# A change to a kernel

A Trainium2 kernel in raw Bass. Each change is traced through the code before it is run; then its result is given, and at the end why.

## The inputs

From the reference program:

~~~python
D_MODEL = 1024
BATCH = 1
SEQ = 512
DEPTH = 2
NSA_HEADS = 8
NSA_KV_HEADS = 2
NSA_GROUP = NSA_HEADS // NSA_KV_HEADS
HEAD_DIM = 64
ROPE_DIMS = HEAD_DIM // 4
ROPE_THETA = 500000.0
CMP_BLOCK = 32
CMP_STRIDE = 16
CMP_HIDDEN = 2 * HEAD_DIM
SLC_BLOCK = 64
SLC_TOPK = 16
WINDOW = 512
Q_BLOCK = 128
SLC_Q_CHUNK = 32
NSA_WIDTH = NSA_HEADS * HEAD_DIM
KV_WIDTH = NSA_KV_HEADS * HEAD_DIM
S5_WIDTH = 256
S5_GROUP_CH = 16
S5_GROUPS = S5_WIDTH // S5_GROUP_CH
S5_STATE = 64
N_BRANCHES = 2
N_EXPERT_GROUPS = 4
EXPERTS_PER_GROUP = 8
N_EXPERTS = N_EXPERT_GROUPS * EXPERTS_PER_GROUP
EXPERT_TOP_K = 2
EXPERT_FF = 512
MOE_BLOCK = 128
RMS_EPS = 1e-6
NEG_BIG = -1e30
IN_COLS = NSA_WIDTH + 6 * KV_WIDTH + 3 * NSA_HEADS + S5_WIDTH + N_BRANCHES * D_MODEL
kernel_name = 'hybrid_nsa_s5_hiermoe_trunk'
~~~

The reference program's inputs, by name, type and shape:

~~~text
x: float32 [1, 512, 1024]
positions: int32 [1, 512]
norm_mix: float32 [2, 1024]
norm_ffn: float32 [2, 1024]
w_in: float32 [2, 1024, 3608]
q_gain: float32 [2, 64]
k_gain: float32 [2, 64]
cmp_k_pos: float32 [2, 32, 64]
cmp_k_w1: float32 [2, 2048, 128]
cmp_k_w2: float32 [2, 128, 64]
cmp_v_pos: float32 [2, 32, 64]
cmp_v_w1: float32 [2, 2048, 128]
cmp_v_w2: float32 [2, 128, 64]
s5_a_re: float32 [2, 16, 64]
s5_a_im: float32 [2, 16, 64]
s5_log_dt: float32 [2, 16]
s5_b_re: float32 [2, 16, 64, 16]
s5_b_im: float32 [2, 16, 64, 16]
s5_c_re: float32 [2, 16, 16, 64]
s5_c_im: float32 [2, 16, 16, 64]
s5_d: float32 [2, 256]
s5_glu: float32 [2, 256, 512]
proj_nsa: float32 [2, 512, 1024]
proj_s5: float32 [2, 256, 1024]
w_out: float32 [2, 1024, 1024]
router_group: float32 [2, 1024, 4]
router_group_bias: float32 [2, 4]
router_expert: float32 [2, 1024, 32]
router_expert_bias: float32 [2, 32]
expert_gate: float32 [2, 32, 1024, 512]
expert_up: float32 [2, 32, 1024, 512]
expert_down: float32 [2, 32, 512, 1024]
~~~

## The kernel

This version passes the check below. Parts that the changes do not touch are left out, as marked.

~~~python
from contextlib import ExitStack
import itertools
import numpy as np
import concourse.bass as bass
from concourse import mybir
F32 = mybir.dt.float32
I32 = mybir.dt.int32
BF16 = mybir.dt.bfloat16
ALU = mybir.AluOpType
ACT = mybir.ActivationFunctionType
AX = mybir.AxisListType
P = 128
D = 1024
S = 512
NT = S // P
KD = D // P
DEPTH = 2
HEADS = 8
KVH = 2
GRP = HEADS // KVH
DH = 64
HALF = 8
NCMP = 31
CSTR = 16
CBLK = 32
NST = 8
SCH = 16
S5L = 4
S5J = S // S5L
CH = 2 * SCH
NE = 32
FF = 512
KF = FF // P
CAP = 64
NROOT = 16
PAIRS = NE // 2
NR = 4 + NE
EPS = 1e-6
BIG = 1e30
SCALE = DH ** -0.5
C_Q, C_KC, C_KS, C_G, C_U, C_GA, C_GS = 0, 512, 768, 1280, 1304, 1560, 2584
CW = 256
TWO_PI = 2 * np.pi
PI_1 = 6.28125
PI_2 = float(np.float32(np.float64(int((TWO_PI - PI_1) * 2 ** 21)) / 2 ** 21))
PI_3 = float(np.float32(TWO_PI - PI_1 - PI_2))
PI_MAX = 3.1415925
ROUND = 12582912.0
GATES = [0, 1, 2, 3, 8, 9, 10, 11, 12, 13, 14, 15, 4, 5, 6, 7]
CHUNKS = ([("w_in", C_Q, KD, CW), ("w_in", C_Q + CW, KD, CW), ("w_in", C_KS, KD, CW), ("w_in", C_U, KD, CW),
           ("w_in", C_KC, KD, CW)]
          + [("w_in", C_GA + CW * (g // 2), KD, CW) for g in GATES[::2]]
          + [("proj_s5", 0, 2, D), ("proj_nsa", 0, 4, 512), ("proj_nsa", 512, 4, 512)])
NRING = 4
KEEP = (4, 3, 6)
RING_AT = [0, 1, 2] + [3, 3] + [(c + 2) % NRING for c in range(5, len(CHUNKS))]
def chunk_before(c):
    return max((i for i in range(c) if RING_AT[i] == RING_AT[c]), default=None)
TOKS = [[("tok", c, t) for c in range(2, 6)] for t in range(NT)]
GROUPS = TOKS[0] + TOKS[1] + [("u", 0), ("u", 1)] + TOKS[2] + [("kc", 0), ("vc", 0)] + TOKS[3]
GROUPS += [x for t in range(NT) for x in (("tq", t), ("tk", t))]
GROUPS += [("hid", 0), ("hid", 1), ("cmp", 0), ("cmp", 1), ("tkc", 0)]
GIDX = {g: i for i, g in enumerate(GROUPS)}
NBANK = 3
S5B = 3
FB = 7
# ... lines 67 to 81 stand in the diff
FILL_STEP = fill_steps()
GATE_S5_AT = FILL_STEP[FIDX[("z", 3)]] // 2 + 1
def fills_ending(step):
    return [i for i in range(FILLED, len(FILL)) if FILL_STEP[i] == step]
def key_tiles(unit):
    qt, gp, br = unit
    return 1 if br == CMPB else qt + 1
def head_cols(i):
    return slice((NCMP + 1) * i, (NCMP + 1) * (i + 1))
def first_tr(n):
    return sum(key_tiles(u) for u in UNITS[:n])
def copied(n, kt):
    return sum((key_tiles(u) + 1 - kt % 2) // 2 for u in UNITS[:n]) + kt // 2 + 1
def trunk(nc, a, out):
    with ExitStack() as ctx:
        def sb(name, shape, dt=F32):
            return ctx.enter_context(nc.sbuf_tensor(name, shape, dt))
        sems = {"mix": [], "exp": []}
        def sem(name, part="mix"):
            s = ctx.enter_context(nc.semaphore(name))
            if part:
                sems[part].append(s)
            return s
        x = sb("x", [P, NT, D])
        h = sb("h", [P, NT, D])
        hT = sb("hT", [P, KD, S])
        raw = h
        mergedT = hT
        spare_slot = sb("spare_slot", [P, KD * FF])
        KB = 256
        arena = sb("arena", [P, 130 * KB])
        decay = sb("decay", [P, NST])
        def view(at_kb, *shape):
            n = int(np.prod(shape))
            v = arena[:, int(at_kb * KB):int(at_kb * KB) + n]
            names = "abcd"[:len(shape)]
            if len(shape) == 1:
                return v
            return v.rearrange(f"p ({' '.join(names)}) -> p {' '.join(names)}", **dict(zip(names, shape)))
        slots = [spare_slot] + [view(k, KD * FF) for k in (114, 0, 16, 32, 48)] + [h.rearrange("p t d -> p (t d)")]
        slots += [view(k, KD * FF) for k in (64, 80)] + [hT.rearrange("p k s -> p (k s)")]
        NSLOT = len(slots)
        BODY = 8
        LOADS = 6 * BODY
        KINDS = ("gate", "up", "down")
        def uses(s):
            return len(range(s, LOADS, NSLOT))
        def last_load(s):
            return s + NSLOT * (uses(s) - 1)
        def slot_of(i):
            return slots[i % LOADS % NSLOT].rearrange("p (k n) -> p k n", k=KF if KINDS[i % 6 // 2] == "down" else KD)
        def by_halves(i, last):
            return i < 2 or (last and i >= LOADS - 4)
        def half_of(i):
            return slot_of(i).rearrange("p (e k) n -> p e k n", e=2)
        squares = view(100, D)
        xg = view(96, KD, 2 * CAP)
        xrow = view(100, D + NROOT)
        hid = view(104.25, FF)
        actT = view(106.25, KF, P)
        yslot = view(110, D)
        ytok = [slots[8 + t // 2].rearrange("p (t k d) -> p t k d", t=2, k=2)[:, t % 2] for t in (2, 3, 0, 1)]
        share = spare_slot[:, 0:NT * P].rearrange("p (t c) -> p t c", t=NT)
        share_b = spare_slot[:, NT * P:2 * NT * P].rearrange("p (t c) -> p t c", t=NT)
        diag = spare_slot[:, 3 * NT * P:3 * NT * P + 2 * P].rearrange("p (k c) -> p k c", k=2)
        shareT = spare_slot[:, 2 * NT * P:3 * NT * P].rearrange("p (t c) -> p t c", t=NT)
        ring = [view(8 * i, KD * CW) for i in range(NRING)]
        gates = view(32, 16, S)
        qT = view(64, GRP, S)
        kT = view(72, 2, S)
        w_last = view(64, KD, CW + 24)
        k2 = view(76, 2, KVH + 1, S // 2)
        w1 = view(82, 2, 16, P)
        prob = view(76, 2, GRP, S)
        pT = view(92, 4, S)
        oT = view(100, GRP, S)
        lb = view(100, 2, NST, S5L, CH)
        qn = [view(126 + 2 * t, 512) for t in range(2)] + [view(100 + 2 * t, 512) for t in range(2)]
        s5x = view(100, 2, NST, S5J)
        s5in = view(32, 2, NST, P)
# ... lines 162 to 194 left out
        before = h[:, 2, 0:P]
# ... lines 196 to 290 left out
        states_ready = sem("states_ready")
# ... lines 292 to 294 left out
        fill_done = sem("fill_done")
        fill_evac = sem("fill_evac")
# ... lines 297 to 359 left out
        dve_chain = sem("dve_chain")
# ... lines 361 to 402 left out
        def _(pool):
# ... lines 404 to 416 left out
            step(pool.affine_select(out=ident[:, :], in_=ident[:, :], compare_op=ALU.not_equal, fill=1.0,
                                    base=0, pattern=[[-1, P]], channel_multiplier=1))
            step(pool.affine_select(out=causal[:, :], in_=causal[:, :], compare_op=ALU.is_ge, fill=BIG,
                                    base=0, pattern=[[-1, P]], channel_multiplier=1))
            step(pool.affine_select(out=before[:, :], in_=before[:, :], compare_op=ALU.is_gt, fill=0.0,
                                    base=0, pattern=[[1, P]], channel_multiplier=-1))
            step(pool.affine_select(out=cmpmask[:, :, :], in_=cmpmask[:, :, :], compare_op=ALU.is_ge, fill=BIG,
                                    base=-(CBLK - 1), pattern=[[P, NT], [-CSTR, NCMP + 1]], channel_multiplier=1))
            step(pool.affine_select(out=some[:, :], in_=some[:, :], compare_op=ALU.is_ge, fill=0.0,
# ... lines 426 to 604 left out
                sp.wait_ge(x_tile[t], 16 * (DEPTH + 1))
                sp.dma_start(out[0][P * t:P * t + P, :], x[:, t, :]).then_inc(out_sem, 16)
            sp.wait_ge(out_sem, 16 * NT)
        N_S5_IN = 16 * (2 + 2 + 2 + 2 + 1)
        def ring_count(c):
            return sum(16 * HEADS if CHUNKS[i][0] == "proj_nsa" else 16 for i in range(c + 1) if RING_AT[i] == RING_AT[c])
        @block.tensor
        def _(pe):
            def chunk(c):
                pe.wait_ge(ring_in[RING_AT[c]], ring_count(c))
                return ring[RING_AT[c]].rearrange("p (k n) -> p k n", k=CHUNKS[c][2])
            def turn(t):
                pe.wait_ge(norm["mix", "h"], t + 1)
                for q in range(2):
                    i = 2 * t + q
                    if i >= 4:
                        pe.wait_ge(norm["mix", "hT"], i - 3)
                    for k in range(4):
                        m = pe.transpose(bank[:, 4 + i % 4, P * k:P * k + P],
                                         h[:, t, P * (4 * q + k):P * (4 * q + k) + P], ident[:, :])
                    m.then_inc(norm["mix", "tr"], 1)
            def mm(dst, pairs, tap=None):
                for i, (w, m) in enumerate(pairs):
                    r = pe.matmul(dst, w, m, start=(i == 0), stop=(i == len(pairs) - 1))
                    if tap is not None and i >= len(pairs) - 4:
                        s5_step(("s5k", tap + i - (len(pairs) - 4)))
                return r
            filled = [0, 0]
            def fill(n, one_group=False):
                for left in range(n, 0, -1):
                    i, k = filled
                    if i == len(FILL):
                        return 0
                    if one_group and k == 0 and left < n:
                        return left
                    kind, m = FILL[i]
                    if k == 0 and i:
                        pe.wait_ge(fill_evac, i)
                    if kind == "gate":
                        w = chunk(5 + GATES.index(m) // 2)
                        lhs, rhs = w[:, k, P * (m % 2):P * (m % 2) + P], hT[:, k, :]
                    else:
                        pe.wait_ge(gelu_done, 2)
                        lhs, rhs = w_glu[:, k, P * m:P * m + P], gT[:, k, :]
                    last = k == FLEN[i] - 1
                    r = pe.matmul(bank[:, FB, :], lhs, rhs, start=(k == 0), stop=last)
                    if last:
                        r.then_inc(fill_done, 1)
                    filled[:] = [i + 1, 0] if last else [i, k + 1]
                return 0
            def group(g, tap=None):
                i = GIDX[g]
                if i >= NBANK:
                    pe.wait_ge(pj_evac, i - NBANK + 1)
                b = bank[:, i % NBANK, :]
                kind = g[0]
                if kind == "tok" and g[1] == 2:
                    pe.wait_ge(norm["mix", "hT"], 2 * g[2] + 2)
                if kind == "u":
                    w = chunk(3)
                    r = mm(b, [(w[:, k, P * g[1]:P * g[1] + P], hT[:, k, :]) for k in range(KD)])
                elif kind in ("kc", "vc"):
                    w = chunk(4)
                    o = P * (kind == "vc")
                    r = mm(b, [(w[:, k, o:o + P], hT[:, k, :]) for k in range(KD)], tap)
                elif kind == "tok" and g[1] == 5:
                    pe.wait_ge(last_in, 16)
                    r = mm(b[:, 0:CW + 24], [(hT[:, k, P * g[2]:P * g[2] + P], w_last[:, k, :]) for k in range(KD)])
                elif kind == "tok":
                    w = chunk(g[1] - 2)
                    r = mm(b[:, 0:CW], [(hT[:, k, P * g[2]:P * g[2] + P], w[:, k, :]) for k in range(KD)], tap)
                elif kind == "hid":
                    pe.wait_ge(mix_in, N_MIX_IN)
                    pe.wait_ge(pj_evac, i)
                    pe.wait_ge(cpos_ready, 2)
                    n = KVH + 1
                    for m in range(CSTR):
                        for c in range(2):
                            r = pe.matmul(bank[:, (i + c) % NBANK, 0:n * NCMP].rearrange("p (h c) -> p h c", h=n),
                                          w1[:, c, m, :], k2[:, c, :, m:m + CSTR // 2 * (NCMP - 1) + 1:CSTR // 2],
# ... lines 685 to 692 stand in the diff
                    pe.wait_ge(pj_evac, GIDX[("hid", g[1])] + 1)
                    if g[1] == 0:
                        for hh in range(KVH):
                            r = mm(b[0:NCMP, DH * hh:DH * hh + DH],
                                   [(gcmp[:, 0, NCMP * hh:NCMP * hh + NCMP], w2[:, 0, :])])
                    else:
                        for i in range(4):
                            hh = i % 2
                            r = mm(b[head_cols(i), 0:DH][0:NCMP],
                                   [(gcmp[:, 1, NCMP * hh:NCMP * hh + NCMP], w2[:, 1, :])])
                elif kind == "tq":
                    t = g[1]
                    pe.wait_ge(qk_ready, t + 1)
                    for k in range(GRP):
                        r = pe.transpose(b[:, P * k:P * k + P], qn[t][:, P * k:P * k + P], ident[:, :])
                elif kind == "tk":
                    t = g[1]
                    for k in range(2):
                        o = 512 + 256 * k
                        r = pe.transpose(b[:, P * k:P * k + P], raw[:, t, o:o + P], ident[:, :])
                elif kind == "tkc":
                    pe.wait_ge(kcn_ready, 1)
                    r = pe.transpose(b[:, 0:NCMP], kcn[0:NCMP, :], ident[0:NCMP, 0:NCMP])
                r.then_inc(pj_done, 1)
            def s5_step(g):
                kind = g[0]
                if kind == "s5c":
                    pe.wait_ge(c_placed, 2)
                    for i in range(2):
                        for k in range(2):
                            c = P * (2 * i + k)
                            r = pe.transpose(bank[:, S5B, c:c + P], scm[:, i, k, :], ident[:, :])
                    r.then_inc(s5_tr, 1)
                elif kind == "s5l":
                    pe.wait_ge(lb_ready, 1)
                    pe.wait_ge(s5_mat, 2)
                    for i in range(2):
                        for k in range(2):
                            for j in range(4):
                                r = pe.transpose(bank[:, S5B + 2 * i + k, P * j:P * j + P],
                                                 lb[:, i, 4 * k + j, :, :].rearrange("p a b -> p (a b)"), ident[:, :])
                            r.then_inc(s5_tr, 1)
                elif kind == "s5k":
                    t = g[1]
                    if t == 0:
                        pe.wait_ge(s5_mat, 3)
                    for i in range(2):
                        r = pe.matmul(bank[:, S5B, CH * t:CH * t + CH],
                                      lb[:, i, t, :, :].rearrange("p a b -> p (a b)"),
                                      cT[:, i, t // 4, CH * (t % 4):CH * (t % 4) + CH], start=(i == 0), stop=(i == 1))
                    if t == NST - 1:
                        r.then_inc(taps_done, 1)
                elif kind == "s5v":
                    pe.wait_ge(s5_mat, 6)
                    pe.wait_ge(taps_ready, 10)
                    pe.wait_ge(pj_evac, GIDX[("u", 1)] + 1)
                    for i in range(2):
                        for t in range(NST):
                            r = pe.matmul(bank[:, S5B + 2 * i + t // 4, P * (t % 4):P * (t % 4) + P], s5in[:, i, t, :],
                                          us5[:, t, :], start=True, stop=True)
                            if i == 1 and t == NST - 1:
                                r.then_inc(chunk_done, 1)
                            fill(1)
                else:
                    pe.wait_ge(states_ready, 2)
                    for k, i in [(s // S5L, s % S5L) for s in range(g[1], g[2])]:
                        cols = slice(S5J * i, S5J * i + S5J)
                        for part in range(3):
                            for j in range(4):
                                t = 4 * k + j
                                w = toep[:, t, i, :] if part == 0 else s5out[:, part - 1, t, i, :]
                                m = us5[:, t, :] if part == 0 else s5x[:, part - 1, t, :]
                                r = pe.matmul(bank[CH * j:CH * j + CH, S5B + k, cols], w, m,
                                              start=(part == 0), stop=(part == 2))
                            if i == S5L - 1 and part == 2:
                                r.then_inc(y_done, 1)
                            if part < 2 or i % 2 == 0:
                                fill(1)
            def scores(n):
                qt, gp, br = UNITS[n]
                nk = NCMP if br == CMPB else P * (qt + 1)
                if br == CMPB:
# ... lines 775 to 783 left out
                for i in range(4):
                    g, j = 2 * gp + i // 2, i % 2
                    pe.wait_ge(exp_done, 4 * n if UNITS[n - 1][2] == CMPB and i == 0 else 4 * (n - 1) + i + 1)
# ... lines 787 to 791 left out
            def values(n):
                qt, gp, br = UNITS[n]
                c0 = first_tr(n)
                nt = key_tiles(UNITS[n])
                u = n // 3
                def turn_tile(kt):
# ... lines 798 to 800 left out
                    for i in range(1 if br == CMPB else 4):
                        if kt == 0:
                            pe.wait_ge(p_ready, 4 * n + (4 if br == CMPB else i + 1))
                        r = pe.transpose(bank[:, 4 + kt % 2, P * i:P * i + P], prob[:, n % 2, i, P * kt:P * kt + P], ident[:, :])
                    r.then_inc(tr_done, 1)
                def add_tile(kt):
                    c = c0 + kt
                    pe.wait_ge(evac_dve if kt % 2 else evac_act, copied(n, kt))
                    if br == CMPB:
# ... lines 810 to 818 left out
                if br == CMPB and u >= 1:
# ... lines 820 to 823 left out
                fill(1)
# ... lines 825 to 971 left out
                    for rows in range(2) if last else (None,):
                        landed(*((6 * pp + 4, 6 * pp + 5) if rows is None else (6 * pp + 4 + rows,)))
                        for half in range(2):
                            if rows != 1:
                                wait_reg(pe, y_ready, it * 2 + (1 + half))
                            r = both(bank[:, 4 + half, :], actT, 6 * pp + 4, slice(512 * half, 512 * half + 512), KF, rows)
                            if half == 0 and rows != 0:
                                r.then_inc(half_done, 1)
                    r.then_inc(down_free, 1)
                pe.wait_ge(rows_in, 16)
                turn_rows()
                pe.wait_ge(rounds_ready, 1)
                nb = pe.value_load(rounds[0:1, 0:1], min_val=1, max_val=MAXR)
                earlier = pe.value_load(rounds[0:1, 1:2], min_val=0, max_val=PAIRS * (MAXR - 1))
                with pe.Fori(0, nb * (PAIRS // BODY) - 1) as q:
                    for pp in range(BODY):
                        pair(pp, q * BODY, False)
                for pp in range(BODY):
                    pair(pp, earlier + (PAIRS - BODY), pp == BODY - 1)
                pe.wait_ge(shares_copied, 1)
                for t, half in NEAR:
                    by_products = l == DEPTH - 1 and t == NT - 1
                    if t == 0:
                        wait_reg(pe, y_ready, earlier * 2 + (2 * PAIRS + 1 + half))
                    r = pe.matmul(bank[:, NEAR_BANK[t] + half, :], shareT[:, t, :], yslot[:, 512 * half:512 * half + 512],
                                  start=True, stop=not by_products)
                    if by_products:
                        pe.wait_ge(y_tok[t], 16)
                        pe.wait_ge(diag_ready, 2)
                        for k in range(2):
                            r = pe.matmul(bank[:, NEAR_BANK[t] + half, :], diag[:, k, :],
                                          ytok[t][:, k, 512 * half:512 * half + 512], start=False, stop=(k == 1))
                    r.then_inc(y_near, 1)
            pe.wait_ge(pool_const, N_IDENT)
            pe.wait_ge(dve_const, 1)
            for i in range(4):
                pe.matmul(bank[:, 3, :], ident[:, :], bbw.rearrange("p i t c -> p (i t c)"), start=True, stop=True)
            pe.wait_ge(pool_const, N_POOL)
            pe.wait_ge(dve_const, N_DVE_CONST)
            pe.sem_inc(pe_left, 1)
            for l in range(DEPTH):
                filled[:] = [0, 0]
                enter(pe, mix_clear, l)
                turn(0)
                group(("tok", 2, 0))
                turn(1)
                group(("tok", 3, 0))
                pe.wait_ge(x_tile[NT - 1], 16 * (l + 1))
                group(("tok", 4, 0))
                turn(2)
                group(("tok", 5, 0))
                turn(3)
                for c in range(2, 6):
                    group(("tok", c, 1))
                pe.wait_ge(norm["mix", "hT"], 2 * NT)
                group(("u", 0))
                group(("u", 1))
                s5_step(("s5c", 0))
                for c in range(2, 6):
                    group(("tok", c, 2))
                group(("kc", 0))
                s5_step(("s5l", 0))
                group(("vc", 0), tap=0)
                group(("tok", 2, 3), tap=4)
                for c in range(3, 6):
                    group(("tok", c, 3))
                s5_step(("s5v", 0))
                for t in range(NT):
                    group(("tq", t))
                    group(("tk", t))
                    fill(1)
                group(("hid", 0))
                s5_step(("s5y", 0, 1))
                group(("cmp", 0))
                group(("cmp", 1))
                s5_step(("s5y", 1, S5L))
                group(("tkc", 0))
                s5_step(("s5y", S5L, 2 * S5L))
                assert filled == [FILLED, FILL_AHEAD % KD]
                pe.wait_ge(pj_evac, len(GROUPS))
# ... lines 1052 to 1058 stand in the diff
                    values(n)
                fill(FLEN[0] * len(FILL))
                pe.wait_ge(fill_evac, len(FILL))
                pe.wait_ge(sT_ready, 2)
                merge()
                project_out_and_route()
                leave(pe, left_mix)
                enter(pe, exp_clear, l)
                experts(l)
                leave(pe, left_exp)
                pe.sem_inc(pe_left, 1)
        @block.scalar
        def _(act):
            def square(l, t):
                act.wait_ge(x_tile[t], 16 * (l + 1))
                if t:
                    act.wait_ge(norm["mix", "sums"], t)
                act.activation(squares, x[:, t, :], ACT.Square, accum_out=stat[:, 0, t:t + 1])\
                   .then_inc(norm["mix", "sums"], 1)
            def root(t):
                act.wait_ge(norm["mix", "mean"], t + 1)
                act.activation(stat[:, 2, t:t + 1], stat[:, 1, t:t + 1], ACT.Sqrt).then_inc(norm["mix", "root"], 1)
            def ffn_square(t, c):
                act.wait_ge(x_mixed, 2 * t + c + 1)
                act.activation(junk, x[:, t, 512 * c:512 * c + 512], ACT.Square, accum_out=halves[:, c, t:t + 1])\
                   .then_inc(norm["ffn", "sums"], 1)
            def ffn_norm(t):
                ffn_square(t, 0)
                for c in range(2 if t < NT - 1 else 1):
                    act.wait_ge(xt_turned, 2 * t + c + 1)
                    if t >= 2:
                        act.wait_ge(logit_mm, t - 1)
                    act.activation(xT[:, t % 2, 4 * c:4 * c + 4, :].rearrange("p k t -> p (k t)"), bank[:, 4 + c, :], ACT.Copy)\
                       .then_inc(xt_copied, 1)
                act.wait_ge(norm["ffn", "sums"], 2 * t + 1)
                ffn_square(t, 1)
                act.dma_start(x_rows[P * t:P * t + P, 0:D], x[:, t, :]).then_inc(x_out, 16)
                act.wait_ge(norm["ffn", "mean"], t + 1)
                act.activation(stat[:, 2, t:t + 1], stat[:, 1, t:t + 1], ACT.Sqrt).then_inc(norm["ffn", "root"], 1)
                act.wait_ge(norm["ffn", "rstd"], t + 1)
                act.dma_start(x_rows[P * t:P * t + P, D:D + NROOT], row_root[:, t, :]).then_inc(x_out, 16)
            def evac(g):
                i = GIDX[g]
                act.wait_ge(pj_done, i + 1)
                b = bank[:, i % NBANK, :]
                kind = g[0]
                if kind == "u":
                    for j in range(4):
                        for i in range(S5L):
                            r = act.activation(us5[CH * (S5L - 1 - i):CH * (S5L - i), 4 * g[1] + j, :],
                                               b[CH * j:CH * j + CH, i:S:S5L], ACT.Copy)
                elif kind in ("kc", "vc"):
                    o = 1 if kind == "vc" else 0
                    for hh in range(KVH):
                        rows = slice(DH * hh, DH * hh + DH)
                        for e in range(2):
                            r = act.activation(k2[DH * e:DH * e + DH, o, hh, :], b[rows, e:S:2], ACT.Copy)
                elif kind == "tok":
                    if g[1] == 5:
                        act.activation(gsig[:, g[2], :], b[:, CW:CW + 24], ACT.Copy).then_inc(ng_copied, 1)
                    r = act.activation(raw[:, g[2], CW * (g[1] - 2):CW * (g[1] - 1)], b[:, 0:CW], ACT.Copy)
                elif kind == "hid":
                    act.activation(hb[:, g[1]:g[1] + 1], b[:, KVH * NCMP:KVH * NCMP + 1], ACT.Copy).then_inc(act_chain, 1)
                    act.wait_ge(act_chain, g[1] + 1)
                    r = act.activation(gcmp[:, g[1], 0:2 * NCMP], b[:, 0:2 * NCMP], ACT.Gelu_apprx_tanh,
                                       bias=hb[:, g[1]:g[1] + 1])
                elif kind == "cmp":
                    if g[1] == 0:
                        r = act.activation(kcraw[0:NCMP, :], b[0:NCMP, 0:P], ACT.Copy)
                    else:
                        act.wait_ge(kv_zero, 2)
                        for i in range(4):
                            o = DH * (i % 2)
                            r = act.activation(vcs[head_cols(i), i // 2, o:o + DH][0:NCMP], b[head_cols(i), 0:DH][0:NCMP], ACT.Copy)
                elif kind == "tq":
                    r = act.activation(qT[:, :, P * g[1]:P * g[1] + P], b.rearrange("p (g t) -> p g t", g=GRP), ACT.Copy,
                                       scale=-SCALE)
                elif kind == "tk":
                    r = act.activation(kT[:, :, P * g[1]:P * g[1] + P],
                                       b[:, 0:2 * P].rearrange("p (g t) -> p g t", g=2), ACT.Copy)
# ... lines 1139 to 1147 left out
            def evac_fill(i):
                act.wait_ge(fill_done, i + 1)
                kind, m = FILL[i]
                if kind == "gate":
                    r = act.activation(gates[:, m, :], bank[:, FB, :], ACT.Tanh, scale=0.5)
                elif m < 2:
                    r = act.activation(zval[:, m, :], bank[:, FB, :], ACT.Copy, scale=0.5)
                else:
                    r = act.activation(zsig[:, m - 2, :], bank[:, FB, :], ACT.Tanh, scale=0.5)
                r.then_inc(fill_evac, 1)
            def table_of(function, n):
                act.activation(hb[:, 0:1], some[:, :], function).then_inc(act_chain, 1)
                act.wait_ge(act_chain, n)
            def gelus(k):
                act.wait_ge(y_done, k + 1)
                act.activation(gT[:, k, :].rearrange("p (c i) -> p i c", i=S5L),
                               bank[:, S5B + k, :].rearrange("p (i c) -> p i c", i=S5L), ACT.Gelu_apprx_tanh)\
                   .then_inc(gelu_done, 1)
            def exp(n, i):
                qt, gp, br = UNITS[n]
                if n >= 2 and i == 0:
                    act.wait_ge(tr_done, first_tr(n - 1))
                act.wait_ge(max_ready, 4 * n + (4 if br == CMPB else i + 1))
                if br == CMPB:
                    p, s = prob[:, n % 2, 0, head_cols(i)], bank[:, 0, head_cols(i)]
                else:
                    p, s = (y[:, i, 0:P * (qt + 1)] for y in (prob[:, n % 2], bank))
                act.activation(p, s, ACT.Exp, scale=-1.0,
                               bias=nbias[:, n % 2, i:i + 1], accum_out=rsum[:, n % 2, i:i + 1])\
                   .then_inc(exp_done, 1)
            def evac_prob(n, kt):
                w = P if UNITS[n][2] == CMPB else 4 * P
                c = first_tr(n) + kt
                act.wait_ge(tr_done, c + 1)
                if c >= 4:
                    act.wait_ge(pv_done, c - 3)
                act.activation(pT[:, c % 4, 0:w], bank[:, 4, 0:w], ACT.Copy).then_inc(evac_act, 1)
            def evac_heads(n):
                qt, gp, br = UNITS[n]
                act.wait_ge(pv_done, first_tr(n + 1))
                act.activation(oT[:, 2 * gp:2 * gp + 2, P * qt:P * qt + P],
                               bank[:, 6, 0:2 * P].rearrange("p (g t) -> p g t", g=2), ACT.Copy)\
                   .then_inc(o_evac, 1)
            def load_x(t):
                act.dma_start(x[:, t, :], a["x"][0][P * t:P * t + P, :]).then_inc(x_tile[t], 16)
            load_x(1)
            act.wait_ge(dve_const, N_DVE_CONST)
            act.dma_start(pos_i[:, 0:NT], a["positions"][0].rearrange("(t p) -> p t", p=P),
                          allow_slow_non_contiguous=True).then_inc(x_in, 16)
            act.dma_start(pos_i[0:NCMP, NT:NT + 1],
                          a["positions"][0, CBLK - 1:S].rearrange("(c o) -> c o", o=1)[0:(NCMP - 1) * CSTR + 1:CSTR, :],
                          allow_slow_non_contiguous=True).then_inc(x_in, 16)
            for l in range(DEPTH):
                enter(act, mix_clear, l)
                act.activation(hb[:, 0:1], some[:, :], ACT.Sqrt)
                for t in range(NT):
                    if t == NT - 1:
                        for g in TOKS[0][:2]:
                            evac(g)
                    square(l, t)
                    if l == 0 and t < 2:
                        load_x(t + 2)
                    root(t)
                for g in TOKS[0][2:]:
                    evac(g)
                if l == 0:
                    act.wait_ge(rope_angle, 2)
                    act.activation(sint[:, :, :], ang, ACT.Sin).then_inc(rope_done, 1)
                    act.activation(cost[:, :, :], angc, ACT.Sin).then_inc(rope_done, 1)
                act.wait_ge(s5_in, N_S5_IN)
                act.activation(s5v[:, 0, :], sa[:, 2, :], ACT.Exp).then_inc(s5_dt, 1)
                act.wait_ge(s5_ang, 1)
                act.activation(s5v[:, 4, :], s5v[:, 1, :], ACT.Exp).then_inc(s5_trig, 1)
                act.wait_ge(s5_ang, 3)
                act.activation(s5v[:, 5, :], s5v[:, 2, :], ACT.Sin).then_inc(s5_trig, 1)
                act.activation(s5v[:, 6, :], s5v[:, 3, :], ACT.Sin).then_inc(s5_trig, 1)
                for g in TOKS[1] + [("u", 0)]:
                    evac(g)
                qk_roots(0)
                evac(("u", 1))
                qk_roots(1)
                for g in TOKS[2] + [("kc", 0), ("vc", 0)] + TOKS[3]:
                    evac(g)
                qk_roots(2)
                evac_fill(0)
                qk_roots(3)
                act.wait_ge(ng_copied, NT)
                act.activation(gsig.rearrange("p t n -> p (t n)"), gsig.rearrange("p t n -> p (t n)"), ACT.Tanh, scale=0.5)\
                   .then_inc(gsig_ready, 1)
                evac_fill(1)
# ... lines 1238 to 1244 stand in the diff
                evac(("cmp", 0))
                evac(("cmp", 1))
# ... lines 1247 to 1257 stand in the diff
                    exp(0, i)
                for n in range(len(UNITS)):
                    for i in fills_ending(2 * n):
                        evac_fill(i)
                    evac_prob(n, 0)
                    for i in fills_ending(2 * n + 1):
                        evac_fill(i)
                    for i in range(4):
                        if n + 1 < len(UNITS):
                            exp(n + 1, i)
                        if i == 1 and key_tiles(UNITS[n]) > 2:
                            evac_prob(n, 2)
                    if UNITS[n][2] == WIN:
                        evac_heads(n)
                for i in fills_ending(2 * len(UNITS)):
                    evac_fill(i)
                enter(act, exp_clear, l)
                for t in range(NT):
                    ffn_norm(t)
                act.wait_ge(r_exp_in, 1)
                act.activation(rs[:, 8:12, :].rearrange("p g t -> p t g"), lg[:, :, 0:4], ACT.Exp).then_inc(r_exp, 1)
                act.wait_ge(r_exp_in, 2)
                act.activation(rs[:, 7, :], rs[:, 6, :], ACT.Exp).then_inc(r_exp, 1)
                leave(act, left_mix)
                act.wait_ge(rounds_ready, 1)
                nb = act.value_load(rounds[0:1, 0:1], min_val=1, max_val=MAXR)
                act.sem_inc(y_ready, 2)
                act.sem_inc(yslot_free, 1)
                with act.Fori(0, nb * PAIRS) as it:
                    wait_reg(act, gate_free, it * 2 + 2)
                    act.activation(hid, bank[:, 2, :], ACT.Silu, scale=slot_root).then_inc(silu_done, 1)
                    wait_reg(act, at_done, it + 1)
                    act.activation(actT.rearrange("p a b -> p (a b)"), bank[:, 6, :], ACT.Copy).then_inc(at_ready, 1)
                    wait_reg(act, half_done, it + 1)
                    wait_reg(act, yslot_free, it + 1)
                    act.activation(yslot[:, 0:512], bank[:, 4, :], ACT.Copy).then_inc(y_ready, 1)
                    wait_reg(act, down_free, it + 1)
                    act.activation(yslot[:, 512:1024], bank[:, 5, :], ACT.Copy).then_inc(y_ready, 1)
                leave(act, left_exp)
        @block.vector
        def _(dve):
            TT, TS, STT = dve.tensor_tensor, dve.tensor_scalar, dve.scalar_tensor_tensor
            def bc(ap, n):
                shape = list(ap.shape)
                return ap.unsqueeze(len(shape)).broadcast_to(shape + [n])
            def mid(ap, n):
                p, m = ap.shape
                return ap.unsqueeze(1).broadcast_to([p, n, m])
            def reduce_angle(link, src, k, sin_in, cos_in, last):
                link.do(TS(k, src, 1.0 / TWO_PI, ROUND, ALU.mult, ALU.add))
                link.do(TS(k, k, ROUND, None, ALU.subtract))
                link.do(STT(sin_in, k, -PI_1, src, ALU.mult, ALU.add))
                link.do(STT(sin_in, k, -PI_2, sin_in, ALU.mult, ALU.add))
                link.do(STT(sin_in, k, -PI_3, sin_in, ALU.mult, ALU.add))
                link.do(TS(cos_in, sin_in, np.pi / 2, None, ALU.add))
                link.do(TS(k, cos_in, float(np.pi), TWO_PI, ALU.is_gt, ALU.mult))
                link.do(TT(cos_in, cos_in, k, ALU.subtract))
                TS(cos_in, cos_in, PI_MAX, -PI_MAX, ALU.min, ALU.max).then_inc(last, 1)
                TS(sin_in, sin_in, PI_MAX, -PI_MAX, ALU.min, ALU.max).then_inc(last, 1)
            dve.memset(bbw[:, :, :, :], 0.0).then_inc(dve_const, 1)
            dve.memset(pos_i, 0).then_inc(dve_const, 1)
            inv = (np.float32(500000.0) ** (-np.arange(0, 16, 2, dtype=np.float32) / np.float32(16)))
            for i in range(HALF):
                m = dve.memset(invf[:, i:i + 1], float(inv[i]))
            m.then_inc(dve_const, 1)
            for i in range(NE):
                m = dve.memset(desc[:, i:i + 1], float(NE - i))
            m.then_inc(dve_const, 1)
            for i in range(8):
                m = dve.memset(thr[:, i:i + 1], float(CAP * (i + 1)))
            m.then_inc(dve_const, 1)
            dve.wait_ge(pool_const, N_POOL)
            dve.wait_ge(dve_const, N_DVE_CONST)
            link0 = Chain(dve, sem("rope_chain", None))
            def angles():
                link0.do(TS(half_i, half_i, SCH, SCH, ALU.bitwise_and, ALU.bitwise_xor))
                link0.do(dve.tensor_copy(of_half[:, :], half_i))
                link0.do(TS(of_half[:, :], of_half[:, :], 1.0 / SCH, None, ALU.mult))
                dve.wait_ge(x_in, 32)
                link0.do(dve.tensor_copy(posf, pos_i))
# ... lines 1338 to 1355 left out
            for l in range(DEPTH):
# ... lines 1357 to 1542 left out
                def chunk_scan():
# ... lines 1544 to 1564 left out
                    TT(s5x[:, 0, :, 1:S5J], s5w[0][:, :, 0:n], s5w[2][:, :, 0:n], ALU.subtract).then_inc(states_ready, 1)
                    dve.wait_ge(states_ready, 1)
                    link(TT(w[0], w[3], rc, ALU.mult))
                    do(TT(w[2], w[1], rs_, ALU.mult))
                    TT(s5x[:, 1, :, 1:S5J], s5w[0][:, :, 0:n], s5w[2][:, :, 0:n], ALU.add).then_inc(states_ready, 1)
# ... lines 1570 to 1583 left out
                def maximum(n, i):
                    qt, gp, br = UNITS[n]
# ... lines 1586 to 1588 left out
                    if br == CMPB:
# ... lines 1590 to 1596 left out
                def weigh(n):
                    qt, gp, br = UNITS[n]
# ... lines 1599 to 1604 left out
                    if br == CMPB and qt == 0:
                        do(TS(s, s, some[:, 0:1], None, ALU.mult))
                    if br == CMPB:
# ... lines 1608 to 1621 left out
                for n in range(len(UNITS)):
                    weigh(n)
                    for i in range(4):
                        if n + 1 < len(UNITS):
                            maximum(n + 1, i)
                        if i % 2 and key_tiles(UNITS[n]) > i:
# ... lines 1628 to 1853 left out
~~~

## The check

Each version is built for the chip and then run in the instruction-level simulator with its race detector on. The run must end, and the outputs must be finite and agree with the reference within bounds. A version can fail by a data race, a semaphore race, a deadlock, NaN or inf, wrong values, a read of memory that it has not written, or a refusal by the build. The simulator fills memory that was never written with NaN and refuses most reads of bytes that still belong to an earlier tile. The race detector takes semaphore waits and drains, with what follows from them, as order. Queue order serves between TensorE's matmuls and transposes, except in the row-tile case below; on another engine it does not order a compute instruction's write after an earlier compute instruction's read, whatever the distance. It also counts as data races, when nothing orders them, two engines on one PSUM bank and 32-partition quadrant, reads included; two matmuls from different row tiles of one tiling mode into one bank and quadrant; and two Pool instructions in which different Q7 cores both read or both write the same 16 partitions, the cores being counted from each operand's start partition. A wait on an engine's compute instruction covers its earlier compute instructions. Most reads of SBUF or PSUM bytes last written under another tensor's name are refused, padding included.

## Change 1, to the kernel above

~~~diff
--- before.py
+++ after.py
@@ -67,15 +67,15 @@
 FILL = [("gate", i) for i in GATES[:8]] + [("z", m) for m in range(4)] + [("gate", i) for i in GATES[8:]]
 FIDX = {g: i for i, g in enumerate(FILL)}
 FLEN = [KD if g[0] == "gate" else 2 for g in FILL]
-FILL_AHEAD = 52
+FILL_AHEAD = 60
 FILLED = FILL_AHEAD // KD
 CMPB, SLC, WIN = range(3)
 UNITS = [(qt, gp, br) for qt in range(NT) for gp in range(GRP // 2) for br in range(3)]
-FILL_AT = [5, 4, 3, 2]
+FILL_AT = {u: (5, 4, 3, 2)[u[0]] - (u[2] == CMPB) for u in UNITS}
 NEAR = [(t, half) for t in range(4) for half in range(2)]
 NEAR_BANK = [4, 0, 6, 2]
 def fill_steps():
-    at = itertools.accumulate(x for u in UNITS for x in (FILL_AT[u[0]] - 1, 1))
+    at = itertools.accumulate(x for u in UNITS for x in (FILL_AT[u] - 1, 1))
     at = list(at)
     ends = [sum(FLEN[:i + 1]) - FILL_AHEAD for i in range(len(FILL))]
     return [next((n for n, d in enumerate(at) if d >= e), len(at)) for e in ends]
@@ -685,8 +685,8 @@
                                           start=(m == 0), stop=(m == CSTR - 1))
                             if m == CSTR - 1 and c == 0:
                                 r.then_inc(pj_done, 1)
-                        if m % 4 < 3:
-                            fill(1)
+                            if c == 0 or m % 4 == 3:
+                                fill(1)
                     r.then_inc(pj_done, 1)
                     return
                 elif kind == "cmp":
@@ -1052,7 +1052,7 @@
                 pe.wait_ge(gelu_done, 1)
                 scores(0)
                 for n in range(len(UNITS)):
-                    rest = fill(FILL_AT[UNITS[n][0]] - 1, one_group=True)
+                    rest = fill(FILL_AT[UNITS[n]] - 1, one_group=True)
                     if n + 1 < len(UNITS):
                         scores(n + 1)
                     fill(rest)
@@ -1238,7 +1238,7 @@
                 for t in range(NT):
                     evac(("tq", t))
                     evac(("tk", t))
-                for i in range(2, 4):
+                for i in range(2, 5):
                     evac_fill(i)
                 evac(("hid", 0))
                 evac(("hid", 1))
@@ -1247,11 +1247,11 @@
                 qk_roots(NT)
                 table_of(ACT.Tanh, 3)
                 act.wait_ge(states_ready, 2)
-                evac_fill(4)
+                evac_fill(5)
                 gelus(0)
                 evac(("tkc", 0))
                 table_of(ACT.Tanh, 4)
-                evac_fill(5)
+                evac_fill(6)
                 table_of(ACT.Gelu_apprx_tanh, 5)
                 gelus(1)
                 for i in range(4):
~~~

### Trace

1. The diff, hunk by hunk.
 - Constants: `FILL_AHEAD` 52 to 60, so `FILLED` is 7. `FILL_AT` becomes a dict over `UNITS`, one less for `CMPB`. `fill_steps` indexes by unit. `FILL_STEP` and `GATE_S5_AT` follow.
 - `hid` on the PE: `fill(1)` moves inside the `c` loop. Touches bank 7, `fill_evac`, `fill_done`, ring chunks.
 - PE unit loop: `fill(FILL_AT[UNITS[n]] - 1, one_group=True)`.
 - ACT: `evac_fill(4)` joins 2 and 3, ahead of `evac(("hid", 0))`.
 - ACT: after `act.wait_ge(states_ready, 2)`, `evac_fill(5)` replaces 4; later 6 replaces 5.

2. Does the assert `filled == [FILLED, FILL_AHEAD % KD]` hold? `s5v` gives 16 and the tq loop 4. `hid` gave 12; now it gives 16 for c=0 plus 4 for c=1, so 20. `s5y` fills 3 times for even `i` and 2 for odd: (0,1) gives 3, (1,4) gives 7, (4,8) gives 10. The sum is 60, hence [7, 4], equal to 60//8 and 60%8. It holds.

3. Can the fills before the units block? Counts at `hid` run 20 to 40.
 - Group 2 ends at 24, group 3 at 32, group 4 at 40, the last being the fill after c=1, m=15.
 - Group 3 waits `fill_evac` 3 and group 4 waits 4. ACT gives these by `evac_fill(2)` and `(3)`, after the tq/tk evacuations, whose PE work is already issued.
 - `evac_fill(4)` waits `fill_done` 5, which needs no `hid` evacuation.
 - `s5y(0,1)` starts group 5 at 40 and waits `fill_evac` 5: given.
 - `s5y(1,4)` goes 43, 45, 48. Group 6 starts at i=3 and waits `fill_evac` 6. ACT reaches `evac_fill(5)` after cmp and `states_ready`, before `gelus(0)`, so it does not need `y_done`.
 - `s5y(4,8)` goes 50, 53, 55. Group 6 ends at 56 and group 7 waits 7, given by `evac_fill(6)` after tkc and before `gelus(1)`.
 No cycle in the printed lines. The ring loader is left out.

4. Is `r.then_inc(pj_done, 1)` after `hid` still on the right matmul? `fill` has its own local `r`, so the outer `r` is the c=1, m=15 matmul. `mm` with a tap likewise attaches an increment after later matmuls have been emitted. The accumulations of `hid` use banks `(i + c) % 3`, the fill uses bank 7: neither `start` flag reaches the other's bank, since the Trainium skill's PSUM page limits the clearing to one bank and the written quadrants.

5. Unit loop. Per-unit totals: qt=0 gives 4+5+5 twice = 28, qt=1 gives 22, qt=2 16, qt=3 10. The sum is 76 = 136 - 60, so the final fill has nothing left. For qt=3 `CMPB` the call is `fill(0)`, an empty range that returns 0.
 `at` begins 3, 4, 8, 9, 13, 14. Ends: group 7 at 4, step 1; z0 at 6 and z1 at 8, step 2; z2 at 10 and z3 at 12, step 4; the next gate at 20, step 8.
 Trip n=1: z0 ends, `one_group` returns 2, `scores(2)` is issued, then z1 waits for z0's evacuation. ACT has `fills_ending(2)` first in its n=1 trip, after `exp(1, i)`, whose scores preceded. Trip n=2: z2 ends with the first fill, then `scores(3)`, then z3 waits for z2, which `fills_ending(4)` covers. The last trip ends at 76, step 23, and `fills_ending(23)` covers it. `GATE_S5_AT` becomes 4//2+1 = 3, one unit after z3's evacuation, by the same formula. No stall.

6. Where do the moved evacuations write? `gates = view(32, 16, S)` gives gate m the 2 KiB at 32+2m KB. `GATES` is 0,1,2,3,8,9,10,11,12,...,15,4,...,7. Evacuations 0 to 3 write 32 to 40 KB, exactly `s5in` (2*8*128*4 = 8 KiB). Gate 0 is written after 8 fills, when the i=0 matmuls of `s5v` are over; gates 2 and 3 come after `s5v` as a whole. Those close. `evac_fill(4)` writes gate 8, at 48 to 50 KB.

7. What ordered the write at 48 KB before? Old counts: 32 after `hid`, 35 after `s5y(0,1)`, so group 4 ended at 40 in `s5y(1,4)`, behind PE's `pe.wait_ge(states_ready, 2)`. ACT also had `act.wait_ge(states_ready, 2)` directly ahead of `evac_fill(4)`. Now `fill_done` 5 comes from `hid`, ahead of PE's wait, and ACT's write stands ahead of its own wait. Both orders against the DVE scan are gone for gate 8.

8. Does another wait order the scan before it? `chunk_scan` ends with `TT(s5x[:, 0, :, 1:S5J], s5w[0]..., s5w[2]...)` and its pair. `s5x` is at 100 to 108 KB, over `qn[2]` and `qn[3]` at 100 to 104 KB, which PE reads in tq 2 and 3. So the scan's last reads of `s5w` must follow those transposes, and `qk_ready` 4, which PE waits for earlier, cannot cover them. `mix_in` concerns loads; what `cpos_ready` follows is left out. Nothing printed before group 4 orders the scan's end.

9. Does the scan's scratch lie at 48 KB? The line placing `s5w` is left out. Four buffers, w[0] to w[3], of the shape [P, 8, 128] that their use suggests take 4 KiB each: 16 KiB, the size of gates 8 to 15 at 48 to 64 KB. The gate order agrees: the four gates over `s5in` first, 8 to 15 only behind `states_ready`, 4 to 7 last. ACT's `states_ready` wait has no other evident use, since `gelus` is covered by `y_done`. If so, ACT writes 48 to 50 KB while DVE may still read or write scan scratch there. The inference is strong but not proved by a printed address.

10. Gate 9 by `evac_fill(5)` and gate 10 by `evac_fill(6)` remain behind ACT's wait, and gate 7 of the list falls in the units. Only group 4 is exposed.

11. Weighing. The counts, assert, chains and steps close. The exposed access is ACT's Tanh into `gates[:, 8, :]` against the DVE scan, lacking `states_ready` on both paths. The forecast is a data race, with doubt left by the unprinted address of `s5w`.

Verdict before the run: it fails with a data race (chance of passing: 36 in 100).

### Result

The version failed with a data race.

~~~text
RaceCondition: Single-core race (core 0)
WRITE(arena) without proper synchronization with prior op READ(arena) which is DVE instruction #335, but this WRITE is only synchronized with DVE instructions through #328.
Prior Instruction I-10078 : DVE TensorScalarPtr wait:S[dve_chain]>=227 out=[dt.float32@arena_set+13312:[[33280, 128], [1, 128]]] in=[dt.float32@decay_set:[[8, 128], [0, 128]], 0, dt.float32@arena_set+12288:[[33280, 128], [1, 128]]] op0=AluOpType.mult reverse0=False op1=AluOpType.add reverse1=False apply_transpose=False is_tensor_scalar_addr=False is_scalar_tensor_tensor=True is_tensor_tensor_scan=True negate_second_output=False  update:S[dve_chain]++1
Current Instruction I-8438 : ACT Activation wait:S[fill_done]>=5 out=[dt.float32@arena_set+12288:[[33280, 128], [1, 512]]] in=[dt.float32@bank_set+3584:[[4096, 128], [1, 512]], 0, 0.5, 0] func=ActivationFunctionType.Tanh  update:S[fill_evac]++1
~~~

## Trying a fix

Steps 7 to 9 found it: `evac_fill(4)`, which waits `fill_done` 5, writes gate 8 at float 12288, 48 KB, which DVE #335 reads; ACT knows DVE only through #328. The write needs `states_ready` 2, yet must precede `cmp`, since `s5y(0,1)` waits for `fill_evac` 5.

~~~diff
--- before.py
+++ after.py
@@ -1239,8 +1239,10 @@
                     evac(("tq", t))
                     evac(("tk", t))
-                for i in range(2, 5):
+                for i in range(2, 4):
                     evac_fill(i)
                 evac(("hid", 0))
                 evac(("hid", 1))
+                act.wait_ge(states_ready, 2)
+                evac_fill(4)
                 evac(("cmp", 0))
                 evac(("cmp", 1))
~~~

The second `states_ready` increment follows the scan's read, so the gate 8 write is ordered. No cycle arises: PE itself waits for `states_ready` 2 in `s5y(0,1)` before it issues `cmp`, so the scan cannot need a `cmp` evacuation, and `hid` needs only `fill_evac` 4. Counts stay as traced. The remaining risk is a hidden fault in left-out DVE lines that use the earlier `GATE_S5_AT`, or in the ring loader; passing is likelier. Chance of passing: 77 in 100.

The patched version passed the check.

The pass confirms the order and shows no deadlock in the simulator; the patched version was not run on a chip. The patch cures the fault. It keeps the fill counts and the early end of group 4 in `hid`, and gives up `evac_fill(4)` ahead of the scan's end and of both `hid` evacuations. The later `act.wait_ge(states_ready, 2)` stays, now redundant. The forecast's remaining risk, in left-out lines, did not show.

## Why change 1 failed

The deciding rule is in the message and in the Trainium skill's architecture overview: engines run in parallel and are ordered only through semaphores. Before the change, `act.wait_ge(states_ready, 2)` directly ahead of `evac_fill(4)` protected these bytes, and so did PE's own wait ahead of group 4's last matmul. A chip could be harmed too, since the Tanh may overwrite scan input before DVE reads it, giving wrong states; not run.

The trace in hindsight. The forecast was right. Step 7 decided it, by finding both `states_ready` waits gone for gate 8; step 8 added that no printed wait replaces them. Step 5 is false in "step 23, and `fills_ending(23)` covers it": 24 units give 48 entries, the total 76 is reached at index 47, and `fills_ending(2 * n + 1)` at n = 23 covers it. The conclusion there is unaffected. Step 9 rested on the left-out placement of `s5w`; the message settles that scan scratch lies there, with input at 48 KB and output 4 KiB higher, as guessed. The patched version's pass also settles, for the simulator, that a wait on `states_ready` ahead of `evac(("cmp", 0))` makes no deadlock.

To carry over. When an evacuation is moved earlier on an engine's queue, list the waits it now precedes on that engine and on the producer's, and check who still uses the bytes it writes.
